# A change to a kernel

A Trainium2 kernel in Tile for eight cores. Each change is traced through the code before it is run; then its result is given, and at the end why.

## The inputs

From the reference program:

~~~python
D_MODEL = 1024
BATCH = 1
SEQ = 512
DEPTH = 2
DEC_BATCH = 1
DEC_SEQ = 512
PAST_LEN = 128
HEAD_DIM = 128
N_MEM = 256
MEM_HEADS = 4
MEM_WIDTH = MEM_HEADS * HEAD_DIM
DIL_GROUPS = ((128, 1), (512, 4), (2048, 16))
DIL_HEADS = 8
DIL_WIDTH = DIL_HEADS * HEAD_DIM
GLA_HEADS = 4
GLA_DK = D_MODEL // 2 // GLA_HEADS
GLA_DV = D_MODEL // GLA_HEADS
GLA_KW = GLA_HEADS * GLA_DK
GLA_VW = GLA_HEADS * GLA_DV
GLA_RANK = 16
GLA_TAU = 16.0
GLA_CHUNK = 64
BRANCH_A = DIL_WIDTH + MEM_WIDTH
BRANCH_B = GLA_VW + MEM_WIDTH
IN_A = 3 * len(DIL_GROUPS) * DIL_WIDTH + MEM_WIDTH + BRANCH_A
IN_B = 2 * GLA_KW + GLA_VW + 2 * GLA_RANK + MEM_WIDTH + BRANCH_B
N_A = (DEPTH + 1) // 2
N_B = DEPTH // 2
EPS = 1e-6
NEG = -1e30
kernel_name = 'hybrid_dilated_gla_memory_encoder'
F32 = jnp.float32
_drawn_inputs = setup_float32
def setup_float32(seed: int = 0) -> dict:
    key = jax.random.key(0)
    ks = jax.random.split(key, 24)
    def w(k, shape, fan_in):
        return jax.random.normal(k, shape, F32) * (fan_in ** -0.5)
    def gain(k, shape):
        return 1.0 + 0.02 * jax.random.normal(k, shape, F32)
    return {
        'x_prompt': jax.random.normal(ks[0], (BATCH, SEQ, D_MODEL), F32),
        'x_sample': jax.random.normal(ks[1], (DEC_BATCH, DEC_SEQ, D_MODEL), F32),
        'mem_prompt': jax.random.normal(ks[2], (BATCH, N_MEM, D_MODEL), F32),
        'mem_sample': jax.random.normal(ks[3], (DEC_BATCH, N_MEM, D_MODEL), F32),
        'a_ln': gain(ks[4], (N_A, D_MODEL)),
        'a_win': w(ks[5], (N_A, D_MODEL, IN_A), D_MODEL),
        'a_mln': gain(ks[6], (N_A, D_MODEL)),
        'a_wmem': w(ks[7], (N_A, D_MODEL, 2 * MEM_WIDTH), D_MODEL),
        'a_wout': w(ks[8], (N_A, BRANCH_A, D_MODEL), BRANCH_A),
        'b_ln': gain(ks[9], (N_B, D_MODEL)),
        'b_win': w(ks[10], (N_B, D_MODEL, IN_B), D_MODEL),
        'b_wg_f': w(ks[11], (N_B, GLA_RANK, GLA_KW), GLA_RANK),
        'b_bg_f': 0.1 * jax.random.normal(ks[12], (N_B, GLA_KW), F32),
        'b_wg_b': w(ks[13], (N_B, GLA_RANK, GLA_KW), GLA_RANK),
        'b_bg_b': 0.1 * jax.random.normal(ks[14], (N_B, GLA_KW), F32),
        'b_onorm': gain(ks[15], (N_B, GLA_DV)),
        'b_mln': gain(ks[16], (N_B, D_MODEL)),
        'b_wmem': w(ks[17], (N_B, D_MODEL, 2 * MEM_WIDTH), D_MODEL),
        'b_wout': w(ks[18], (N_B, BRANCH_B, D_MODEL), BRANCH_B),
        'lnf': gain(ks[19], (D_MODEL,)),
    }
def setup_float32(seed=0):
    import zlib
    import numpy as np
    out = dict(_drawn_inputs(seed))
    spreads = {}
    factors = {'a_ln': 8.0,
     'a_mln': 8.0,
     'b_ln': 3.149,
     'b_bg_f': 4.2,
     'b_bg_b': 11.96,
     'b_onorm': 55.752,
     'b_mln': 23.995,
     'lnf': 8.049}
    for name, (base, spread) in spreads.items():
        noise = np.random.default_rng([zlib.crc32(name.encode()), seed]).standard_normal(out[name].shape)
        drawn = base * np.exp(spread * noise) if base else spread * noise
        out[name] = __import__('jax').numpy.asarray(drawn.astype(out[name].dtype))
    for name, factor in factors.items():
        out[name] = (out[name] * factor).astype(out[name].dtype)
    return out
def setup_inputs():
    return {k: jnp.asarray(v).astype(jnp.bfloat16) for k, v in setup_float32(0).items()}
~~~

## The kernel

This version passes the check below. Parts that the changes do not touch are left out, as marked.

~~~python
import numpy as np
from concourse import bass, mybir
from concourse.libnrt import (
    PhysicalAddress,
    get_dma_mask_from_physical,
    logical_to_physical_core_id,
)
AF = mybir.ActivationFunctionType
OP = mybir.AluOpType
AX = mybir.AxisListType
ET = mybir.EngineType
F32 = mybir.dt.float32
F16 = mybir.dt.float16
BF16 = mybir.dt.bfloat16
D = 1024
EPS = 1e-6
INVS = 128.0 ** -0.5
def input_shard_spec():
    return {}
def _tables():
    u = np.arange(128)
    d1 = np.zeros((128, 4, 512), np.float32)
# ... lines 23 to 38 left out
PLAN = """
    pv2 gf ms0 ms1 ma0 mp0 mx0 mg0 ma1 mT0 ve2 d03 mE0 q3 tt03 ex03 d02 mp1 sg0 tt02 qe3 mg1 nr03 ex02
    mx1 q0 th0 nr02 sl0 t02 qe0 mT1 pe02 qm mE1 q5 qme mk qe5 d00 mke d01 tt00 q4 tt01 dist2 m1 pv3 qe4
    mr mx sgm ve3 mrc mn o02 thm q1 mu02 slm t03 qe1 q2 ex00 ex01 nr00 pe03 sg1 nr01 qe2 t00 th1 d11
# ... lines 43 to 46 left out
ON_DVE = """
    m2e mE0 qe1 qe2 qe4 qme
"""
def _phys(arm):
    me = arm.logical % 8
    base = arm.logical - me
    par = arm.node_id_4 & 1
    return me, [
        logical_to_physical_core_id(base + i, par, trn_type="TRN2") for i in range(8)
    ]
def _engines(ps, pd, taken, count):
    free = get_dma_mask_from_physical(ps, pd) & ~taken
    es = [e for e in range(16) if free >> e & 1][:count]
    assert len(es) == count
    return sum(1 << e for e in es)
def _transfer(pd, mask, sem, src, dst):
    pa = PhysicalAddress.from_phys(pd)
    return bass.RemoteDMATransfer(
        dma_engine_mask=mask,
        srcs=[bass.Src(src)],
        dsts=[bass.Dst(dst, rid=pa.rid, pnc=pa.pnc, write_sem=sem)],
    )
CHIP = [list(range(8))]
def _group_send(tc, cc, parts):
    for arm in tc.SwitchCoreId([ET.Pool], n=256):
        me, phys = _phys(arm)
        g0 = me - me % 4
        for sem, src_of, dst in parts:
            taken, tr = 0, []
            for j in range(4):
                m = _engines(phys[me], phys[g0 + j], taken, 4)
                taken |= m
                tr.append(_transfer(phys[g0 + j], m, sem.sem, src_of(j), dst(me % 4)))
            cc.remote_dma_fused(tr)
def kernel(tc, ins, outs):
    nc = tc.nc
    V, S, P, T = nc.vector, nc.scalar, nc.gpsimd, nc.tensor
# ... lines 84 to 92 left out
    with ExitStack() as st:
        cp = st.enter_context(tc.sbuf_pool(name="const", bufs=1))
        wp = st.enter_context(tc.sbuf_pool(name="work", bufs=2))
        r1 = st.enter_context(tc.sbuf_pool(name="r1", bufs=1, reuse_waits="tile"))
        r2 = st.enter_context(tc.sbuf_pool(name="r2", bufs=1))
        K = 1024
        p_z = st.enter_context(tc.psum_pool(name="pz", bufs=2))
        p_s = st.enter_context(tc.psum_pool(name="ps", bufs=2))
        p_t = st.enter_context(tc.psum_pool(name="pt", bufs=1))
        p_o = st.enter_context(tc.psum_pool(name="po", bufs=1))
        def zp():
            return p_z.tile([128, 512], F32, name="zp")
        def zp16():
            return p_z.tile([128, 8, 128], F16, name="zp")
        id32 = r1.tile([128, 128], F32, name="id32", offset=20 * K)
        nc.scalar.dma_start(out=id32[:], in_=id32_d[:, :])
        gsb = cp.tile([128, 4, 8], BF16, name="gsb")
        gain = lambda n: ins[n][0].rearrange("(p k) -> p k", k=8)
        nc.scalar.dma_start(out=gsb[:, 0, :], in_=gain("a_ln"))
        wz = cp.tile([128, 512], BF16, name="wz")
        V.memset(wz[:], 0.0)
        wa = cp.tile([128, 1], F32, name="wa")
        S.activation(wa[:], wz[:, 0:1], AF.Exp)
        pid = nc.sync.partition_id()
        rr = nc.sync.snap(pid % 4)
        xt = r1.tile([128, 4, D], BF16, name="xt", offset=0)
        mt = cp.tile([128, 2, D], BF16, name="mt", tag="mt")
        xres = cp.tile([128, D], BF16, name="xres")
        for arm in tc.SwitchCoreId([ET.SP], n=256):
            me, _ = _phys(arm)
            xs = ins["x_prompt" if me < 4 else "x_sample"][0]
            xv = xs.rearrange("(u r) d -> u r d", r=4)
            for r in range(4):
                nc.sync.dma_start(out=xt[:, r, :], in_=xv[:, r, :])
        gf = cp.tile([128, 4, 8], F32, name="gf")
        V.tensor_copy(gf[:, 0, :], gsb[:, 0, :])
        id16 = cp.tile([128, 128], F16, name="id16")
        V.tensor_copy(id16[:], id32[:])
        idb = cp.tile([128, 128], BF16, name="idb")
        V.tensor_copy(idb[:], id32[:])
        def wview(w):
            return w.rearrange("(p k) n -> p k n", k=8)
        awin = wview(ins["a_win"][0])
        bwin = wview(ins["b_win"][0])
        wv = cp.tile([128, 8, 3, 256], BF16, name="wv", tag="wv")
        wqk = cp.tile([128, 6, 8, 256], BF16, name="wqk", tag="wqk")
        wg = cp.tile([128, 8, 256], BF16, name="wg", tag="wg")
        wqm = cp.tile([128, 8, 128], BF16, name="wqm", tag="wqm")
        wgm = cp.tile([128, 8, 128], BF16, name="wgm")
        def ld(out, in_):
            nc.sync.dma_start(out=out, in_=in_)
        wmem = {}
        def load_mem(nm):
            t = cp.tile([128, 8, 2, 128], BF16, name=f"w{nm}")
            v = wview(ins[nm][0])
            for c in range(2):
                ld(t[:, :, c, :], v[:, :, bass.ds(rr * 128 + 512 * c, 128)])
            wmem[nm] = t
        slope = cp.tile([128, 2], F32, name="slope")
        dist = cp.tile([128, 4, 768], BF16, name="dist", tag="dist")
        wblr = cp.tile([128, 8, 32], BF16, name="wblr")
        wbvg = cp.tile([128, 8, 512], BF16, name="wbvg")
        wbm = cp.tile([128, 8, 2, 128], BF16, name="wbm")
        wgate = cp.tile([32, 2, 128], BF16, name="wgate")
        P.memset(wgate[:], 0.0)
        bgb = cp.tile([128, 2], BF16, name="bgb")
        onb = cp.tile([128, 256], BF16, name="onb")
        lnfb = cp.tile([128, D], BF16, name="lnfb")
        mk = cp.tile([128, 2, 128], F32, name="mk")
        with tc.manual_schedule(engines={ET.SP}):
# ... lines 163 to 204 left out
            wbq = cp.tile([128, 8, 2, 128], BF16, name="wbq", tag="mt")
            for c in range(2):
                ld(wbq[:, :, c, :], bwin[:, :, bass.ds(rr * 128 + 512 * c, 128)])
        bgf = cp.tile([128, 2], F32, name="bgf")
        flip = [0]
        def evac(out, in_, scale=None, eng=None):
            flip[0] ^= 1
            if (flip[0] if eng is None else eng == "v"):
                if scale is None:
                    V.tensor_copy(out, in_)
                else:
                    V.tensor_scalar(out, in_, scale, None, OP.mult)
            else:
                if scale is None:
                    S.copy(out, in_)
                else:
                    S.activation(out, in_, AF.Copy, scale=scale)
        nhalf = cp.tile([128, 4], F32, name="nhalf")
        V.memset(nhalf[:], -0.5)
        epst = cp.tile([128, 1], F32, name="epst")
        V.memset(epst[:], EPS)
        sq_junk = cp.tile([128, D], BF16, name="sqj")
        sq_junk2 = cp.tile([128, D], BF16, name="sqj2", tag="h2s")
        def rstd_of(rs, ms):
            V.tensor_scalar(rs, ms, EPS, None, OP.add)
            P.tensor_tensor(rs, rs, nhalf[:, 0 : rs.shape[1]], OP.pow)
        def rstd_act(rs, ms, bias):
            S.activation(rs, ms, AF.Sqrt, bias=bias)
            return V.reciprocal(rs, rs)
        def gain_mul(out, ps, gi, k0, k1):
            V.tensor_tensor(
                out, ps, gf[:, gi, k0:k1].unsqueeze(2).to_broadcast([128, k1 - k0, 128]),
                OP.mult)
        hT = r2.tile([128, 8, 512], F16, name="hT", offset=0)
        vA = cp.tile([128, 4, 3, 256], F16, name="vA", tag="vA")
        def v_mm(ps, r, a, b):
            for k in range(8):
                T.matmul(
                    ps[:, 256 * a : 256 * b], hT[:, k, 128 * r : 128 * r + 128],
                    wv[:, k, a:b, :], start=k == 0, stop=k == 7,
                )
        def v_evac(ps, r):
            evac(vA[:, r, :, :], ps[:, 0:768].rearrange("p (g c) -> p g c", c=256), eng="s")
        def proj_v(r):
            ps = p_s.tile([128, 1024], F32, name="sc")
            v_mm(ps, r, 0, 2)
            v_mm(ps, r, 2, 3)
            v_evac(ps, r)
        def x_T():
            wps = p_s.tile([128, 1024], F32, name="sc")
            for i in range(11):
                T.matmul(wps[:, 0:512], wz[:, 0:128], wz[:], start=True, stop=True)
            ss = [cp.tile([128, 1], F32, name=f"ssx{r}") for r in range(4)]
            rs = [cp.tile([128, 1], F32, name=f"rsx{r}") for r in range(4)]
            ss3 = cp.tile([128, 1], F32, name="ssx3b")
            xh = [r1.tile([128, 128, 8], F16, name=f"xhx{r}", offset=(8 + 2 * r) * K)
                  for r in range(4)]
            ps = {}
            def rstd(r):
                rstd_of(rs[r][:], ss[r][:])
            def scale(r):
                V.tensor_scalar(xh[r][:], xt[:, r, :].rearrange("t (p k) -> t p k", k=8),
                                rs[r][:], None, OP.mult)
            def tr(r):
                ps[r] = (zp16(), (p_t, p_o)[r % 2].tile([128, 8, 128], F16, name=("pt", "ov")[r % 2]))
                for k in range(8):
                    T.transpose(ps[r][k > 4][:, k, :], xh[r][:, :, k], id16[:])
            def out(r):
                o = slice(128 * r, 128 * r + 128)
                gain_mul(hT[:, 0:5, o], ps[r][0][:, 0:5, :], 0, 0, 5)
                for k in range(5, 8):
                    S.activation(hT[:, k, o], ps[r][1][:, k, :], AF.Copy,
                                 scale=gf[:, 0, k : k + 1])
            with tc.manual_schedule(engines={ET.DVE, ET.Activation, ET.Pool}):
                for r in range(3):
                    S.activation(sq_junk[:], xt[:, r, :], AF.Square, scale=1.0 / 32,
                                 accum_out=ss[r][:])
                rstd(0)
                scale(0)
                tr(0)
                rstd(1)
                V.scalar_tensor_tensor(sq_junk2[:, 0:512], xt[:, 3, 0:512], 1.0 / 1024, xt[:, 3, 0:512],
                                       OP.mult, OP.mult, accum_out=ss3[:])
                S.activation(sq_junk[:, 512:1024], xt[:, 3, 512:1024], AF.Square, scale=1.0 / 32,
                             accum_out=ss[3][:])
                scale(1)
                tr(1)
                rstd(2)
                out(0)
                V.tensor_scalar(rs[3][:], ss[3][:], ss3[:], EPS, OP.add, OP.add)
                P.tensor_tensor(rs[3][:], rs[3][:], nhalf[:, 0:1], OP.pow)
                scale(2)
                out(1)
                pv = p_s.tile([128, 1024], F32, name="sc")
                v_mm(pv, 0, 0, 1)
                tr(2)
                scale(3)
                tr(3)
                out(2)
                out(3)
            v_mm(pv, 0, 1, 2)
            v_mm(pv, 0, 2, 3)
            v_evac(pv, 0)
        hmT = r2.tile([128, 8, 256], F16, name="hmT", offset=8 * K)
        wmg = [cp.tile([128, 8, 2, 128], F16, name="wmga"),
               r2.tile([128, 8, 2, 128], F16, name="wmgb", offset=12 * K)]
        def mem_gain(l, w):
            P.tensor_tensor(
                wmg[l][:].rearrange("p k c e -> p k (c e)"), w[:].rearrange("p k c e -> p k (c e)"),
                gf[:, 2 * l + 1, :].unsqueeze(2).to_broadcast([128, 8, 256]), OP.mult)
        grow = cp.tile([128, D], BF16, name="grow")
        ld(grow[:], ins["b_ln"][0:1, :].to_broadcast([128, D]))
        def projT(w_of_k, n_out, rhs_of_k, ps=None):
            ps = zp() if ps is None else ps
            for k in range(8):
                T.matmul(ps[0:n_out, :], w_of_k(k), rhs_of_k(k), start=k == 0, stop=k == 7)
            return ps
        def dist_scale(f):
            V.tensor_scalar(dist[:], dist[:], f, None, OP.mult)
        yb = [cp.tile([128, 4, 128], BF16, name=f"yb{i}", tag=f"yb{i}") for i in range(3)]
        yr = [cp.tile([128, 4, 128], BF16, name=f"yr{i}", tag=f"yr{i}") for i in range(3)]
        qk = {}
        def proj_qk(hh, i, eng=None):
            ps = projT(
                lambda k: wqk[:, i, k, 128 * hh : 128 * hh + 128], 128,
                lambda k: hT[:, k, :],
            )
            t = cp.tile([128, 512], F16, name=f"qk{hh}{i}", tag=f"qk{hh}{i}")
            evac(t[:], ps[:], -INVS if i % 2 == 0 else None, eng)
            qk[hh, i] = t
        def silu_mm(w_of_k, rhs, nm, ps=None):
            ps = projT(w_of_k, 128, rhs, ps)
            th = wp.tile([128, 512], F32, name="th")
            S.activation(th[:], ps[:], AF.Tanh, scale=0.5)
            return ps, th, nm
        def silu_mul(ps, th, nm):
            sg = cp.tile([128, 512], F32, name=nm, tag=nm)
            V.scalar_tensor_tensor(sg[:], th[:], 1.0, ps[:], OP.add, OP.mult)
            return sg
        def silu_gate(*a):
            return silu_mul(*silu_mm(*a))
        hTk = lambda k: hT[:, k, :]
        def d_score(hh, r):
            sl = slice(128 * r, 128 * r + 128)
            sc = p_s.tile([128, 1024], F32, name="sc")
            T.matmul(sc[:, 0:512], qk[hh, 0][:, sl], qk[hh, 1][:], start=True, stop=True)
            for i in range(2):
                o = 512 + 128 * i
                T.matmul(sc[:, o : o + 128], qk[hh, 2 + 2 * i][:, sl],
                         qk[hh, 3 + 2 * i][:, sl], start=True, stop=True)
            return sc
        def d_bias(r, sc):
            sb = wp.tile([128, 768], F32, name="sb")
            nm = wp.tile([128, 1], F32, name="nm", bufs=4)
            V.tensor_tensor_reduce(sb[:], dist[:, r, :], sc[:, 0:768], 1.0, 3e38, OP.add, OP.min,
                                   nm[:])
            return sb, nm
        def d_exp(sb, nm):
            pr = wp.tile([128, 768], F16, name="pr")
            L = wp.tile([128, 1], F32, name="L", bufs=4)
            S.activation(pr[:], sb[:], AF.Exp, bias=nm[:], scale=-1.0, accum_out=L[:])
            return pr, L
        def d_norm(pr, L):
            rl = wp.tile([128, 1], F32, name="rl", bufs=4)
            V.reciprocal(rl[:], L[:])
            V.tensor_scalar(pr[:], pr[:], rl[:], 0.5, OP.mult, OP.mult)
        def d_T(pr):
            pt = p_t.tile([128, 1024], F16, name="pt")
            for b in range(6):
                T.transpose(pt[:, 128 * b : 128 * b + 128], pr[:, 128 * b : 128 * b + 128],
                            id16[:])
            return pt
        def d_out(hh, r, pts):
            ov = p_o.tile([128, 512], F32, name="ov")
            hs = slice(128 * hh, 128 * hh + 128)
            vs = [vA[:, rk, 0, hs] for rk in range(4)] + [vA[:, r, 1, hs], vA[:, r, 2, hs]]
            for b in range(6):
                T.matmul(ov[:, 0:128], vs[b], pts[:, 128 * b : 128 * b + 128],
                         start=b == 0, stop=b == 5)
            return ov
        def d_gate(r, ov, sg, dst):
            V.tensor_tensor(
                dst[:, :, r::4],
                ov[:, 0:128].rearrange("p (j x) -> p j x", j=4),
                sg[:, 128 * r : 128 * r + 128].rearrange("p (j x) -> p j x", j=4), OP.mult,
            )
        def mem_k_mm(l, ps=None):
            w = wmg[l]
            ps = zp() if ps is None else ps
            for k in range(8):
                T.matmul(ps[:, 0:256], w[:, k, 0, :], hmT[:, k, :], start=k == 0,
                         stop=k == 7)
            return ps
        def mem_v_mm(l, ps=None):
            w = wmg[l]
            ps = zp() if ps is None else ps
            for t in range(2):
                for k in range(8):
                    T.matmul(ps[:, 128 * t : 128 * t + 128],
                             hmT[:, k, 128 * t : 128 * t + 128], w[:, k, 1, :],
                             start=k == 0, stop=k == 7)
            return ps
        def m1_s(qT, kT):
            sc = p_s.tile([128, 1024], F32, name="sc")
            for i in range(4):
                T.matmul(sc[:, 256 * i : 256 * i + 256], qT[:, 128 * i : 128 * i + 128],
                         kT[:], start=True, stop=True)
            return sc
        def m1_max(sc):
            nm = wp.tile([128, 4], F32, name="nmm")
            V.tensor_reduce(nm[:], sc[:].rearrange("p (i m) -> p i m", i=4), AX.X, OP.max,
                            negate=True)
            return nm
        def m1_exp(sc, nm):
            pr = wp.tile([128, 4, 256], F16, name="prm", bufs=1)
            L = wp.tile([128, 4], F32, name="Lm")
            for i in range(4):
                S.activation(pr[:, i, :], sc[:, 256 * i : 256 * i + 256], AF.Exp,
                             bias=nm[:, i : i + 1], accum_out=L[:, i : i + 1])
            return pr, L
        def m1_rec(L):
            rl = wp.tile([128, 4], F32, name="rlm")
            V.reciprocal(rl[:], L[:])
            return rl
        def m1_scale(pr, rl):
            for i in range(4):
                P.tensor_scalar(pr[:, i, :], pr[:, i, :], rl[:, i : i + 1], 0.5, OP.mult,
                                OP.mult)
        def m2_T(pr):
            pt = p_t.tile([128, 1024], F16, name="pt")
            for i in range(4):
                for t in range(2):
                    T.transpose(pt[:, 128 * (4 * t + i) : 128 * (4 * t + i) + 128],
                                pr[:, i, 128 * t : 128 * t + 128], id16[:])
            return pt
        def m2(pr):
            pt = m2_T(pr)
            pts = wp.tile([128, 1024], F16, name="ptsm", bufs=1)
            evac(pts[:], pt[:], eng="s")
            return pts
        def m3_mm(pts, vm, ov=None):
            ov = p_o.tile([128, 512], F32, name="ov") if ov is None else ov
            for t in range(2):
                T.matmul(ov[:], vm[:, t, :], pts[:, 512 * t : 512 * t + 512], start=t == 0,
                         stop=t == 1)
            return ov
        def send(src_of, out, slot, nm):
            with tc.collective(replica_groups=CHIP, shared_outs=[out[:]], sems=1,
                               stream=nm) as cc:
                _group_send(tc, cc, [(cc.sems[0], src_of, slot)])
                cc.wait_inc(cc.sems[0], 16, acquire=[out[:]])
        def emit_a(ov, sgm):
            for r in range(4):
                V.tensor_tensor(
                    yb[2][:, :, r::4],
                    ov[:, 128 * r : 128 * r + 128].rearrange("p (j x) -> p j x", j=4),
                    sgm[:, 128 * r : 128 * r + 128].rearrange("p (j x) -> p j x", j=4),
                    OP.mult,
                )
        hs = [slice(0, 512), slice(512, 1024)]
        def nodep(later, first):
            for x in later:
                tc.declare_no_dep(x.ins, first.ins, reason="they use different PSUM banks")
        pc = [slice(0, 512), slice(512, 768), slice(768, 1024)]
        def out_res(xp, p, *res):
            for n, x in enumerate(res):
                T.matmul(xp[p], idb[:], x[:, pc[p]], start=n == 0, stop=False)
        def out_early(xp, p, blocks, wo):
            for l, row in blocks:
                T.matmul(xp[p], l, wo[:, row, pc[p]], start=False, stop=False)
        def out_late(xp, blocks, wo, gain, xg, nm):
            ss = cp.tile([128, 3], F32, name=f"sso{nm}")
            rs = cp.tile([128, 1], F32, name=f"rso{nm}")
            done = []
            for p in range(3):
                mm = [T.matmul(xp[p], l, wo[:, row, pc[p]], start=False,
                               stop=n == len(blocks) - 1) for n, (l, row) in enumerate(blocks)]
                sq = S.activation(sq_junk[:, pc[p]], xp[p], AF.Square, scale=1.0 / 32,
                                  accum_out=ss[:, p : p + 1])
                if p == 2:
                    V.tensor_scalar(ss[:, 0:1], ss[:, 0:1], ss[:, 1:2], EPS, OP.add, OP.add)
                gm = V.tensor_tensor(xg[:, pc[p]], xp[p], gain[:, pc[p]], OP.mult)
                if p == 1:
                    nodep(mm + [gm], done[0])
                    nodep(mm + [sq], done[1])
                done = [sq, gm]
            rstd_act(rs[:], ss[:, 2:3], ss[:, 0:1])
            return rs
        with tc.manual_schedule(engines={ET.PE}):
            x_T()
            woa = r1.tile([128, 12, D], BF16, name="woa", offset=0)
            ld(woa[:], ins["a_wout"][0].rearrange("(b p) n -> p b n", p=128))
            ysend = lambda i: send(lambda j: yb[i][:, j, :], yr[i], lambda m: yr[i][:, m, :],
                                   f"y{i}")
            man = st.enter_context(ExitStack())
            man.enter_context(tc.manual_schedule(engines={ET.DVE, ET.Activation, ET.Pool}))
            proj_v(1)
            for i in range(6):
                proj_qk(0, i, "vs"[i % 2])
                if i == 1:
                    dist_scale(slope[:, 0:1])
            on_dve = set(ON_DVE.split())
            X, ops = {}, {}
            def ev(n, out, in_, scale=None):
                evac(out, in_, scale, "v" if n in on_dve else "s")
            def proj_op(n, w_of_k):
                def f():
                    X[n] = projT(w_of_k, 128, hTk)
                ops[n] = f
            def gate_ops(i, n, w_of_k):
                proj_op(n, w_of_k)
                def tanh():
                    X["t" + n] = wp.tile([128, 512], F32, name="th")
                    S.activation(X["t" + n][:], X[n][:], AF.Tanh, scale=0.5)
                def mul():
                    X["s" + n] = silu_mul(X[n], X["t" + n], n)
                ops["th" + i], ops["sl" + i] = tanh, mul
            gate_ops("0", "sg0", lambda k: wg[:, k, 0:128])
            gate_ops("1", "sg1", lambda k: wg[:, k, 128:256])
            gate_ops("m", "sgm", lambda k: wgm[:, k, :])
            ops["gf"] = lambda: V.tensor_copy(gf[:, 1:4, :], gsb[:, 1:4, :])
            def v_ops(r):
                def mm():
                    X["pv", r] = p_s.tile([128, 1024], F32, name="sc")
                    v_mm(X["pv", r], r, 0, 2)
                    v_mm(X["pv", r], r, 2, 3)
                ops[f"pv{r}"] = mm
                ops[f"ve{r}"] = lambda: ev(
                    f"ve{r}", vA[:, r, :, :], X["pv", r][:, 0:768].rearrange("p (g c) -> p g c", c=256))
            for r in (2, 3):
                v_ops(r)
            def qk_ops(i):
                proj_op(f"q{i}", lambda k: wqk[:, i, k, 128:256])
                def e():
                    t = qk[1, i] = cp.tile([128, 512], F16, name=f"qk1{i}", tag=f"qk1{i}")
                    ev(f"qe{i}", t[:], X[f"q{i}"][:], -INVS if i % 2 == 0 else None)
                ops[f"qe{i}"] = e
# ... lines 542 to 544 left out
            def mem_ops(i):
                def sq():
                    X["ss", i] = cp.tile([128, 1], F32, name=f"ssm{i}")
                    X["rs", i] = cp.tile([128, 1], F32, name=f"rsm{i}")
                    S.activation(sq_junk[:], mt[:, i, :], AF.Square, scale=1.0 / 32,
                                 accum_out=X["ss", i][:])
                def scale():
                    t = X["mh", i] = cp.tile([128, 128, 8], F16, name=f"xhm{i}", tag=("h2s", "yrG")[i])
                    V.tensor_scalar(t[:], mt[:, i, :].rearrange("t (p k) -> t p k", k=8), X["rs", i][:],
                                    None, OP.mult)
                def tr():
                    X["mT", i] = zp16()
                    for k in range(8):
                        T.transpose(X["mT", i][:, k, :], X["mh", i][:, :, k], id16[:])
                ops[f"ms{i}"], ops[f"mx{i}"], ops[f"mT{i}"] = sq, scale, tr
                ops[f"ma{i}"] = lambda: V.tensor_scalar(X["rs", i][:], X["ss", i][:], EPS, None, OP.add)
                ops[f"mp{i}"] = lambda: P.tensor_tensor(X["rs", i][:], X["rs", i][:], nhalf[:, 0:1], OP.pow)
                ops[f"mE{i}"] = lambda: ev(f"mE{i}", hmT[:, :, 128 * i : 128 * i + 128], X["mT", i][:])
                ops[f"mg{i}"] = lambda: mem_gain(i, wmem[("a_wmem", "b_wmem")[i]])
# ... lines 564 to 566 left out
            qmA = cp.tile([128, 512], F16, name="qmA")
            kT_a = cp.tile([128, 256], F16, name="kT0")
            vm_a = cp.tile([128, 2, 128], F16, name="vm0")
            ops["qme"] = lambda: ev("qme", qmA[:], X["qm"][:], INVS)
            def put(k, f):
                def g():
                    X[k] = f()
                return g
# ... lines 575 to 584 left out
            def m2e():
                X["pts"] = wp.tile([128, 1024], F16, name="ptsm", bufs=1)
                ev("m2e", X["pts"][:], X["m2"][:])
# ... lines 588 to 590 left out
            def d_ops(h, r):
# ... lines 592 to 597 left out
                def pe():
                    X["p" + n] = wp.tile([128, 768], F16, name="pts")
                    ev("pe" + n, X["p" + n][:], X["t" + n][:, 0:768])
# ... lines 601 to 606 left out
            def res():
                xo = p_s.tile([128, 1024], F32, name="sc")
                X["xp"] = [xo[:, 0:512], xo[:, 512:768]]
                out_res(X["xp"], 0, xres)
                out_res(X["xp"], 1, xres)
            ops["res"] = res
            def early(i, half):
                blocks = [(yr[0][:, s, :], 2 * s) for s in range(4)] if i == 0 else [
                    (yr[2][:, s, :], 8 + s) for s in range(4)]
                def f():
                    if half == 0:
                        out_early(X["xp"], 0, blocks, woa)
                        return
                    if len(X["xp"]) == 2:
                        X["xp"].append(p_t.tile([128, 512], F32, name="pt")[:, 0:256])
                        out_res(X["xp"], 2, xres)
                    for p in (1, 2):
                        out_early(X["xp"], p, blocks, woa)
                return f
            for i in (0, 2):
# ... lines 627 to 629 left out
            for n in PLAN.split():
                ops[n]()
            xp = X["xp"]
            wob = cp.tile([128, 12, D], BF16, name="wob", tag="wqk")
            ld(wob[:], ins["b_wout"][0].rearrange("(b p) n -> p b n", p=128))
            xg = cp.tile([128, D], F32, name="xg", tag="wa_wmem")
            S.activation(sq_junk[:, 0:1], epst[:], AF.Sqrt)
            rs2 = out_late(xp, [(yr[1][:, s, :], 2 * s + 1) for s in range(4)], woa, grow,
                           xg, "a")
            kt = r1.tile([128, 2, 4, 4, 128], BF16, name="kt", offset=0)
            P.memset(kt[:], 0.0)
            xh2 = cp.tile([128, 128, 8], F16, name="xh2", tag="dist")
            xgv = xg[:].rearrange("t (p k) -> t p k", k=8)
            V.tensor_scalar(xh2[:, 0:80, :], xgv[:, 0:80, :], rs2[:], None, OP.mult)
            S.activation(xh2[:, 80:128, :], xgv[:, 80:128, :], AF.Copy, scale=rs2[:])
            h2s_ = cp.tile([128, 8, 128], F16, name="h2s", tag="h2s")
            h2s = [h2s_[:, 0:4, :], h2s_[:, 4:8, :]]
            h2T_ = cp.tile([128, 2, 4, 4, 128], F16, name="h2T", tag="wv")
            h2T = [h2T_[:, i, :, :, :] for i in range(2)]
            for i in range(2):
                ps = zp16()
                for k in range(4):
                    T.transpose(ps[:, k, :], xh2[:, :, 4 * i + k], id16[:])
                (V.tensor_copy, S.copy)[i](h2s[i], ps[:, 0:4, :])
            with tc.collective(replica_groups=CHIP, shared_outs=[h2T_[:]], sems=2, stream="h") as cc:
# ... lines 655 to 660 left out
            psk = mem_k_mm(1, p_o.tile([128, 512], F32, name="ov"))
            psv = mem_v_mm(1, p_s.tile([128, 1024], F32, name="sc"))
            kT_b = cp.tile([128, 256], F16, name="kT1")
            evac(kT_b[:], psk[:, 0:256], eng="v")
            x2 = cp.tile([128, 2, D], BF16, name="x2", tag="wg")
            for p in (2, 0, 1):
                S.copy(x2[:, 0, pc[p]], xp[p])
            for p in (2, 0, 1):
                V.tensor_tensor(x2[:, 1, pc[p]], xp[p], x2[:, 0, pc[p]], OP.subtract)
            vm_b = cp.tile([128, 2, 128], F16, name="vm1")
            evac(vm_b[:], psv[:, 0:256].rearrange("p (t e) -> p t e", t=2), eng="s")
            S.activation(sq_junk[:, 0:1], epst[:], AF.Exp)
            qB = cp.tile([128, 512], BF16, name="qB", tag="qk00")
            kB = cp.tile([128, 512], BF16, name="kB", tag="qk01")
            qmB = cp.tile([128, 512], F16, name="qmB", tag="qk02")
            lrT = cp.tile([32, 512], F16, name="lrT", tag="qk04")
            ab = r1.tile([128, 2, 512], F32, name="ab", offset=8 * K)
            mn = r1.tile([128, 2, 512], F32, name="mn", offset=12 * K)
            sgo = r1.tile([128, 4, 256], F32, name="sgo", offset=16 * K)
            ex = r1.tile([128, 2, 512], F32, name="ex", offset=20 * K)
            Pf = cp.tile([128, 512], F32, name="Pf")
            Pb = cp.tile([128, 544], F32, name="Pb")
            tab = cp.tile([128, 2, 90], F32, name="tab")
            eq = cp.tile([128, 2, 512], BF16, name="eq", tag="sg0")
            ek = cp.tile([128, 2, 512], F32, name="ek", tag="dist")
            qt = cp.tile([128, 2, 512], BF16, name="qt", tag="sg1")
            k0 = cp.tile([128, 2, 512], F32, name="k0", tag="vA")
            qin = cp.tile([128, 2, 384], BF16, name="qin")
            kin = cp.tile([128, 2, 384], BF16, name="kin")
            kc = cp.tile([128, 2, 3, 128], BF16, name="kc")
            vB = cp.tile([128, 4, 256], BF16, name="vB")
            Sb = cp.tile([128, 2, 3, 256], BF16, name="Sb")
            att = cp.tile([128, 2, 512], BF16, name="att", tag="sgm")
            onf = cp.tile([128, 256], F32, name="onf", tag="qk03")
            ybM = cp.tile([128, 4, 128], BF16, name="ybM", tag="yb0")
            yrM = cp.tile([128, 4, 128], BF16, name="yrM", tag="yr0")
            ybG = cp.tile([128, 4, 2, 128], BF16, name="ybG", tag="wqm")
            yrG = cp.tile([128, 4, 2, 128], BF16, name="yrG", tag="yrG")
            sso = cp.tile([128, 4], F32, name="ssg")
            rso = cp.tile([128, 4], F32, name="rsg")
            yg = cp.tile([128, 4, 256], BF16, name="yg", tag="h2s")
            P.memset(Pb[:, 0:1], 0.0)
            V.tensor_scalar(onf[:], onb[:], 0.5, None, OP.mult)
            V.tensor_copy(bgf[:], bgb[:])
            man.close()
# ... lines 706 to 733 left out
            def exps(d):
                S.activation(ek[:, d, :], ex[:, d, :], AF.Exp, scale=-1.0 / 16)
                S.activation(eq[:, d, :], ex[:, d, :], AF.Exp, scale=1.0 / 16)
                S.activation(tab[:, d, :], tab[:, d, :], AF.Exp, scale=1.0 / 16)
            k0v = k0[:].rearrange("p d (c s i) -> p d c s i", s=4, i=32)
            def kt_mul(d, a):
                s0, s1 = (0, a + 1) if d == 0 else (a, 4)
                (P if s1 - s0 == 1 else V).tensor_tensor(
                    kt[:, d, a, :, 32 * s0 : 32 * s1].rearrange("p c (s i) -> p c s i", i=32),
                    k0v[:, d, :, s0:s1, :],
                    F4(d)[:, :, a, s0:s1].unsqueeze(3).to_broadcast([128, 4, s1 - s0, 32]), OP.mult)
            s12 = lambda ap: ap.unsqueeze(2).to_broadcast([128, 12, 32])
            def decayed(d, between=None):
                qs, ks = (slice(128, 512), slice(0, 384)) if d == 0 else (slice(0, 384), slice(128, 512))
                V.tensor_tensor(k0[:, d, :], ek[:, d, :], kB[:], OP.mult)
                V.tensor_tensor(qt[:, d, :], eq[:, d, :], qB[:], OP.mult)
                V.tensor_tensor(s32(kin[:, d, :]), s32(k0[:, d, ks]), s12(gk(d)), OP.mult)
                if between is not None:
                    between()
                for a in (0, 1, 2, 3) if d == 0 else (3, 0, 1, 2):
                    kt_mul(d, a)
                P.tensor_tensor(s32(qin[:, d, :]), s32(qt[:, d, qs]), s12(gq(d)), OP.mult)
            def kin_T(d):
                pt = p_t.tile([128, 1024], BF16, name="pt")
                for c in range(3):
                    T.transpose(pt[:, 128 * c : 128 * c + 128], kin[:, d, 128 * c : 128 * c + 128], idb[:])
                S.copy(kc[:, d, :, :], pt[:, 0:384].rearrange("p (c i) -> p c i", c=3))
            def val_mm(c, ps=None, a=0, b=8):
                ps = zp() if ps is None else ps
                for k in range(a, b):
                    T.matmul(ps[:], h2T[k // 4][:, c, k % 4, :], wbvg[:, k, :], start=k == 0, stop=k == 7)
                return c, ps
            gcp = []
            def val_out(c, ps):
                if not gcp:
                    gcp.append(r1.tile([128, 4, 256], F32, name="gcp", offset=8 * K))
                S.copy(vB[:, c, :], ps[:, 0:256])
                S.activation(sgo[:, c, :], ps[:, 256:512], AF.Tanh, scale=0.5)
                S.copy(gcp[0][:, c, :], ps[:, 256:512])
            def val_gate(c):
                V.scalar_tensor_tensor(sgo[:, c, :], sgo[:, c, :], 1.0, gcp[0][:, c, :], OP.add, OP.mult)
                P.tensor_tensor(sgo[:, c, :], sgo[:, c, :], onf[:], OP.mult)
            def state_mm(ps, o, d, step):
                c = step if d == 0 else 2 - step
                T.matmul(ps[:, o : o + 256], kc[:, d, c, :], vB[:, c + d, :], start=True, stop=True)
                return ps[:, o : o + 256]
            def state_add(d, step, new):
                i = step - 1 if d == 0 else 2 - step
                V.scalar_tensor_tensor(Sb[:, d, step, :], Sb[:, d, step - 1, :], dcy(d)[:, i : i + 1],
                                       new, OP.mult, OP.add)
            scs = {}
            def intra_mm(d):
                sc = scs[d] = p_o.tile([128, 512], F32, name="ov")
                for c in range(4):
                    for a in range(4):
                        o = 128 * c + 32 * a
                        T.matmul(sc[:, o : o + 32], kt[:, d, a, c, :], qt[:, d, o : o + 32],
                                 start=True, stop=True)
            def intra_mask(d):
                V.tensor_tensor(
                    att[:, d, :].rearrange("p (c i) -> p c i", c=4),
                    scs[d][:].rearrange("p (c i) -> p c i", c=4),
                    mk[:, d, :].unsqueeze(1).to_broadcast([128, 4, 128]), OP.mult)
            def chunk_in(c, fwd=True, bwd=True, local=True):
                o = og[c]
                if local:
                    for d in range(2):
                        T.matmul(o, att[:, d, 128 * c : 128 * c + 128], vB[:, c, :], start=d == 0, stop=False)
                if fwd and c > 0:
                    T.matmul(o, qin[:, 0, 128 * (c - 1) : 128 * c], Sb[:, 0, c - 1, :], start=False,
                             stop=c == 3)
                if bwd and c < 3:
                    T.matmul(o, qin[:, 1, 128 * c : 128 * c + 128], Sb[:, 1, 2 - c, :], start=False, stop=True)
            dg = cp.tile([128, 4, 128], BF16, name="dg")
            def chunk_sq(c):
                i = pairs[0].index(c) if c in pairs[0] else 2 + pairs[1].index(c)
                S.activation(sq_junk[:, 0:256], og[c], AF.Square, scale=1.0 / 16,
                             accum_out=sso[:, i : i + 1])
            def pair_rs(p):
                rstd_act(rso[:, 2 * p : 2 * p + 2], sso[:, 2 * p : 2 * p + 2], epst[:])
            def gate(c):
                V.tensor_tensor(yg[:, c, :], og[c], sgo[:, c, :], OP.mult)
            def pair_gate(p):
                for c in pairs[p]:
                    gate(c)
            def pair_diag(p):
                for i, c in enumerate(pairs[p]):
                    V.tensor_scalar(dg[:, c, :], idb[:], rso[:, 2 * p + i : 2 * p + i + 1], None, OP.mult)
            def chunk_T(ps, c):
                return [
                    T.matmul(ps[:, b, :], yg[:, c, 128 * b : 128 * b + 128], dg[:, c, :],
                             start=True, stop=True) for b in range(2)]
            def emit_b(ov):
                V.tensor_tensor(ybM[:], ov[:].rearrange("p (j t) -> p j t", j=4),
                                sgmb[:].rearrange("p (j t) -> p j t", j=4), OP.mult)
            with tc.manual_schedule(engines={ET.DVE, ET.Activation, ET.Pool}):
# ... lines 830 to 837 left out
                xo = p_s.tile([128, 1024], F32, name="sc")
# ... lines 839 to 842 left out
                lg = [p_o.tile([128, 512], F32, name="ov"), p_t.tile([128, 512], F32, name="pt")]
# ... lines 844 to 885 left out
                sgmb_ = silu_mm(lambda k: wbm[:, k, 1, :], h2k, "sgmb",
                                p_s.tile([128, 512], F32, name="sc"))
# ... lines 888 to 894 left out
                ptm = wp.tile([128, 1024], F16, name="ptsm", bufs=1)
# ... lines 896 to 899 left out
                pz = p_s.tile([128, 1024], F32, name="sc")
# ... lines 901 to 912 left out
                pw = p_t.tile([128, 512], F32, name="pt")
# ... lines 914 to 919 left out
                og = {1: p_o.tile([128, 512], F32, name="ov")[:, 0:256]}
# ... lines 921 to 929 left out
                xp.append(p_t.tile([128, 512], F32, name="pt")[:, 0:256])
# ... lines 931 to 943 left out
                pt = p_o.tile([128, 512], F32, name="ov")[:].rearrange(
# ... lines 945 to 948 left out
                pq = p_s.tile([128, 2, 4, 128], F32, name="sc")
# ... lines 950 to 955 left out
            ob = cp.tile([128, D], BF16, name="ob", tag="sg0")
            fin = r2.tile([128, 8, D], BF16, name="fin", offset=0)
            xl = cp.tile([128, D], F32, name="xl", tag="wa_wmem")
# ... lines 959 to 1001 left out
~~~

## The check

Each version is built for the chip and then run in the instruction-level simulator with its race detector on. The run must end, and the outputs must be finite and agree with the reference within bounds. A version can fail by a data race, a semaphore race, a deadlock, NaN or inf, wrong values, a read of memory that it has not written, or a refusal by the build. The simulator fills memory that was never written with NaN and refuses most reads of bytes that still belong to an earlier tile. Tile gives a tile its slot at its first write; tiles of one tag take their slots in the order in which the code first writes them, while other ready work may be reordered; a deadlock over slots is found when the kernel is built.

## Change 1, to the kernel above

~~~diff
--- before.py
+++ after.py
@@ -112,7 +112,7 @@
         wz = cp.tile([128, 512], BF16, name="wz")
         V.memset(wz[:], 0.0)
         wa = cp.tile([128, 1], F32, name="wa")
-        S.activation(wa[:], wz[:, 0:1], AF.Exp)
+        S.activation(wa[:], wz[:, 0:1], AF.Sqrt)
         pid = nc.sync.partition_id()
         rr = nc.sync.snap(pid % 4)
         xt = r1.tile([128, 4, D], BF16, name="xt", offset=0)
@@ -254,57 +254,72 @@
             wps = p_s.tile([128, 1024], F32, name="sc")
             for i in range(11):
                 T.matmul(wps[:, 0:512], wz[:, 0:128], wz[:], start=True, stop=True)
-            ss = [cp.tile([128, 1], F32, name=f"ssx{r}") for r in range(4)]
-            rs = [cp.tile([128, 1], F32, name=f"rsx{r}") for r in range(4)]
-            ss3 = cp.tile([128, 1], F32, name="ssx3b")
-            xh = [r1.tile([128, 128, 8], F16, name=f"xhx{r}", offset=(8 + 2 * r) * K)
-                  for r in range(4)]
+            col = lambda n: [cp.tile([128, 1], F32, name=f"{n}{r}") for r in range(4)]
+            ssa, ssb, rs = col("ssx"), col("ssy"), col("rsx")
+            dgx = [cp.tile([128, 128], BF16, name=f"dgx{r}") for r in range(4)]
             ps = {}
-            def rstd(r):
-                rstd_of(rs[r][:], ss[r][:])
-            def scale(r):
-                V.tensor_scalar(xh[r][:], xt[:, r, :].rearrange("t (p k) -> t p k", k=8),
-                                rs[r][:], None, OP.mult)
+            def sq_s(r):
+                S.activation(sq_junk[:, 0:512], xt[:, r, 0:512], AF.Square, scale=1.0 / 32,
+                             accum_out=ssa[r][:])
+            def sq_v(r):
+                V.scalar_tensor_tensor(sq_junk2[:, 0:512], xt[:, r, 512:1024], 1.0 / 1024,
+                                       xt[:, r, 512:1024], OP.mult, OP.mult, accum_out=ssb[r][:])
+                V.tensor_scalar(ssb[r][:], ssb[r][:], EPS, None, OP.add)
+            def root(r):
+                S.activation(rs[r][:], ssa[r][:], AF.Sqrt, bias=ssb[r][:])
+            def diag(r):
+                V.reciprocal(rs[r][:], rs[r][:])
+                V.tensor_scalar(dgx[r][:], idb[:], rs[r][:], None, OP.mult)
             def tr(r):
-                ps[r] = (zp16(), (p_t, p_o)[r % 2].tile([128, 8, 128], F16, name=("pt", "ov")[r % 2]))
+                ps[r] = (zp(), (p_t, p_o)[r % 2].tile([128, 512], F32, name=("pt", "ov")[r % 2]))
+                x = xt[:, r, :].rearrange("t (p k) -> t p k", k=8)
                 for k in range(8):
-                    T.transpose(ps[r][k > 4][:, k, :], xh[r][:, :, k], id16[:])
-            def out(r):
-                o = slice(128 * r, 128 * r + 128)
-                gain_mul(hT[:, 0:5, o], ps[r][0][:, 0:5, :], 0, 0, 5)
-                for k in range(5, 8):
-                    S.activation(hT[:, k, o], ps[r][1][:, k, :], AF.Copy,
-                                 scale=gf[:, 0, k : k + 1])
+                    T.matmul(ps[r][k // 4][:, 128 * (k % 4) : 128 * (k % 4) + 128], x[:, :, k],
+                             dgx[r][:], start=True, stop=True)
+            def out_v(r):
+                gain_mul(hT[:, 0:4, 128 * r : 128 * r + 128],
+                         ps[r][0][:].rearrange("p (k t) -> p k t", k=4), 0, 0, 4)
+            def out_s(r):
+                for k in range(4):
+                    S.activation(hT[:, 4 + k, 128 * r : 128 * r + 128],
+                                 ps[r][1][:, 128 * k : 128 * k + 128], AF.Copy,
+                                 scale=gf[:, 0, 4 + k : 5 + k])
             with tc.manual_schedule(engines={ET.DVE, ET.Activation, ET.Pool}):
                 for r in range(3):
-                    S.activation(sq_junk[:], xt[:, r, :], AF.Square, scale=1.0 / 32,
-                                 accum_out=ss[r][:])
-                rstd(0)
-                scale(0)
+                    sq_s(r)
+                    root(r)
+                sq_v(0)
+                sq_v(1)
+                diag(0)
                 tr(0)
-                rstd(1)
-                V.scalar_tensor_tensor(sq_junk2[:, 0:512], xt[:, 3, 0:512], 1.0 / 1024, xt[:, 3, 0:512],
-                                       OP.mult, OP.mult, accum_out=ss3[:])
-                S.activation(sq_junk[:, 512:1024], xt[:, 3, 512:1024], AF.Square, scale=1.0 / 32,
-                             accum_out=ss[3][:])
-                scale(1)
+                sq_v(2)
+                diag(1)
                 tr(1)
-                rstd(2)
-                out(0)
-                V.tensor_scalar(rs[3][:], ss[3][:], ss3[:], EPS, OP.add, OP.add)
-                P.tensor_tensor(rs[3][:], rs[3][:], nhalf[:, 0:1], OP.pow)
-                scale(2)
-                out(1)
-                pv = p_s.tile([128, 1024], F32, name="sc")
-                v_mm(pv, 0, 0, 1)
+                out_v(0)
+                out_s(0)
+                diag(2)
                 tr(2)
-                scale(3)
+                sq_s(3)
+                sq_v(3)
+                root(3)
+                pv = [p_s.tile([128, 1024], F32, name="sc") for i in range(2)]
+                v_mm(pv[0], 0, 0, 1)
+                out_v(1)
+                out_s(1)
+                diag(3)
                 tr(3)
-                out(2)
-                out(3)
-            v_mm(pv, 0, 1, 2)
-            v_mm(pv, 0, 2, 3)
-            v_evac(pv, 0)
+                out_v(2)
+                out_s(2)
+                v_mm(pv[0], 0, 1, 2)
+                v_mm(pv[1], 1, 0, 1)
+                v_mm(pv[0], 0, 2, 3)
+                out_v(3)
+                out_s(3)
+                S.activation(sq_junk[:, 0:1], epst[:], AF.Exp)
+                v_evac(pv[0], 0)
+                v_mm(pv[1], 1, 1, 2)
+                v_mm(pv[1], 1, 2, 3)
+                v_evac(pv[1], 1)
         hmT = r2.tile([128, 8, 256], F16, name="hmT", offset=8 * K)
         wmg = [cp.tile([128, 8, 2, 128], F16, name="wmga"),
                r2.tile([128, 8, 2, 128], F16, name="wmgb", offset=12 * K)]
@@ -481,8 +496,10 @@
                                stop=n == len(blocks) - 1) for n, (l, row) in enumerate(blocks)]
                 sq = S.activation(sq_junk[:, pc[p]], xp[p], AF.Square, scale=1.0 / 32,
                                   accum_out=ss[:, p : p + 1])
-                if p == 2:
+                if p == 1:
                     V.tensor_scalar(ss[:, 0:1], ss[:, 0:1], ss[:, 1:2], EPS, OP.add, OP.add)
+                if p == 2 and nm == "a":
+                    break
                 gm = V.tensor_tensor(xg[:, pc[p]], xp[p], gain[:, pc[p]], OP.mult)
                 if p == 1:
                     nodep(mm + [gm], done[0])
@@ -498,7 +515,6 @@
                                    f"y{i}")
             man = st.enter_context(ExitStack())
             man.enter_context(tc.manual_schedule(engines={ET.DVE, ET.Activation, ET.Pool}))
-            proj_v(1)
             for i in range(6):
                 proj_qk(0, i, "vs"[i % 2])
                 if i == 1:
@@ -640,8 +656,11 @@
             P.memset(kt[:], 0.0)
             xh2 = cp.tile([128, 128, 8], F16, name="xh2", tag="dist")
             xgv = xg[:].rearrange("t (p k) -> t p k", k=8)
-            V.tensor_scalar(xh2[:, 0:80, :], xgv[:, 0:80, :], rs2[:], None, OP.mult)
-            S.activation(xh2[:, 80:128, :], xgv[:, 80:128, :], AF.Copy, scale=rs2[:])
+            S.activation(xh2[:, 0:64, :], xgv[:, 0:64, :], AF.Copy, scale=rs2[:])
+            V.scalar_tensor_tensor(
+                xh2[:, 96:128, :], xp[2].rearrange("t (p k) -> t p k", k=8), rs2[:],
+                grow[:, pc[2]].rearrange("t (p k) -> t p k", k=8), OP.mult, OP.mult)
+            V.tensor_scalar(xh2[:, 64:96, :], xgv[:, 64:96, :], rs2[:], None, OP.mult)
             h2s_ = cp.tile([128, 8, 128], F16, name="h2s", tag="h2s")
             h2s = [h2s_[:, 0:4, :], h2s_[:, 4:8, :]]
             h2T_ = cp.tile([128, 2, 4, 4, 128], F16, name="h2T", tag="wv")
~~~

### Trace

1. The diff, hunk by hunk.
- Warm-up: `wa` is activated with Sqrt in place of Exp.
- `x_T`: removes `xhx0..3` (r1, 8K to 16K), `ss3` and the Pool pow path. Adds columns `ssx`, `ssy`, `rsx` and `dgx0..3` (BF16, 256 bytes each per partition). The transposes become matmuls against diagonals, with F32 PSUM tiles under tags zp, pt and ov. Two `sc` tiles serve `pv[0]` and `pv[1]`.
- `out_late`: the sum of `ss[:, 0:1]` and `ss[:, 1:2]` moves to p = 1. For "a", the loop breaks at p = 2 before `gm`.
- `proj_v(1)` is removed.
- `xh2`: three writers, one of them reading `xp[2]` and `grow`.

2. Warm-up. `wa` reads `wz[:, 0:1]`, which is zero after the memset, and Sqrt of 0 is finite. `wa` only brings in a table set. Table loads are placed by the compiler back end, as the Trainium skill states on its ScalarE page, so the later Exp and Tanh are served. Closed.

3. `tr(r)` operands. `x[:, :, k]` is [128 t, 128 p] in BF16 with a stride of 8, and `dgx[r]` is a BF16 diagonal. The product lhsT.T @ rhs gives [p, t] = x[t, 8p+k] * rs[t], which is the layout `hT[:, k, t]` needs. For k = 0..3 the output goes to columns 0..511 of the zp tile; for k = 4..7 it goes to columns 0..511 of pt or ov. Each is 512 F32, one bank. Four starts in one bank are harmless: each block is one complete matmul, and `first_mm` clears bits rather than data (the skill's PSUM page).

4. Slots of the zp and pt/ov tags. tr(0) takes zp slot 0 and pt; tr(1) takes zp slot 1 and ov; tr(2) needs zp slot 0 and pt again. Their readers `out_v(0)` and `out_s(0)` stand before `tr(2)`. tr(3) needs zp slot 1 and ov, whose readers `out_v(1)` and `out_s(1)` stand before `tr(3)`. No cycle.

5. `sc` slots. `wps` takes one of the two, and its eleven matmuls come first. `pv[0]` takes the other, and `pv[1]` takes the slot of `wps` once those matmuls finish. `v_mm(pv[0], 0, 0, 1)` follows both `out_v(0)` and `out_s(0)`, so all eight k of `hT` for r = 0 are written. `v_mm(pv[1], 1, 0, 1)` follows `out_v(1)` and `out_s(1)`. Columns 0:256, 256:512 and 512:768 of `pv[1]` are filled before `v_evac(pv[1], 1)`, which replaces `proj_v(1)`. Closed.

6. The norm columns: who writes each before its first read? `ssa[r]` is the accumulator of `sq_s(r)`. `ssb[r]` is written only by `sq_v(r)`, through `accum_out=ssb[r][:]` and then the EPS add. `rs[r]` is written by `root(r)`: `S.activation(rs[r][:], ssa[r][:], AF.Sqrt, bias=ssb[r][:])`. So `root(r)` reads `ssb[r]`.

7. The first trips of the loop, in code order:
- r = 0: `sq_s(0)` writes `ssa[0]`; `root(0)` reads `ssa[0]` and `ssb[0]`.
- r = 1: `sq_s(1)`, then `root(1)` reads `ssb[1]`.
- r = 2: `sq_s(2)`, then `root(2)` reads `ssb[2]`.
- Only after the loop come `sq_v(0)` and `sq_v(1)`. `sq_v(2)` comes after `tr(0)`.

Does anything write `ssb[0]` before `root(0)`? `col("ssy")` only calls `cp.tile`, which writes nothing, and no memset names these tiles. The name `ssy` is new.

8. Could the tracking still put `sq_v(0)` ahead of `root(0)`? Dependencies come from the access history as instructions are traced. At `root(0)` the history of `ssb[0]` holds no write, so no read-after-write edge exists. When `sq_v(0)` is traced later, it gets a write-after-read edge behind `root(0)`. Activation is also in the `manual_schedule` list, so `root(0)` keeps its place in that queue as coded. The wanted order is therefore not merely unguarded but reversed. The tile also gets its slot at its first write, in `sq_v(0)`, which comes after the read. The read at `root(0)` hits bytes that `ssy0` never received. The same holds for r = 1 and r = 2.

9. r = 3 as a contrast: `sq_s(3)`, `sq_v(3)`, `root(3)` stand in that order, so `ssb[3]` is written before its read. Only the first three trips are wrong.

10. `out_late`. At p = 1 the add reads `ss[:, 0:1]` and `ss[:, 1:2]`, both accumulated by then; `rstd_act` then takes `ss[:, 2:3]` with that bias. The no-dep lines at p = 1 concern `xp[0]` and `xp[1]`, columns 0:512 and 512:768 of one tile, hence different banks. After the break, `xg[:, 768:1024]` is unwritten. Is it read? `xgv[:, 0:64]` covers columns 0..511 and `xgv[:, 64:96]` covers 512..767. Rows 96:128 come from `xp[2]`, 32 × 8 = 256 columns, times `rs2` and `grow[:, 768:1024]`. That instruction has one PSUM tensor input and SBUF output, which is legal on VectorE. Later copies of `xp[2]` only read it, and same-bank pairs of two engines are serialized. Closed.

11. Space. `dgx` adds 1 KiB and the columns add little; the total cannot be formed from the printed lines.

12. Weighing. One fault stands: `root(0)`, `root(1)` and `root(2)` read `ssy0`, `ssy1` and `ssy2` before any write, on every schedule, since both code order and the recorded dependency fix it. It lies at the start of the kernel, ahead of any output. The expected failure is a read of never-written memory. If the read were let through, NaN would be the next symptom; a refusal by the builder for a tile without a slot is a lesser possibility.

Verdict before the run: it reads memory that it has not written, or goes out of bounds (chance of passing: 3 in 100).

### Result

The version read memory that it had not written, or went out of bounds.

~~~text
concourse.bass_interp.WorkerFailure: Worker process crashed during simulation: 1 (exit code 1), 2 (exit code 1), 3 (exit code 1), 4 (exit code 1), 5 (exit code 1), 6 (exit code 1), 7 (exit code 1), 8 (exit code 1)
Worker 1 raised RuntimeError: Attempt to read data for sbuf tensor ssy0_1770 (id: 55) accessed memory that's uninitialized
(The other workers' errors are in this exception's `raised`, and on stderr.)
~~~

## Trying a fix

Steps 6 to 8 of the trace found this fault: the message's `ssy0_1770`, read on worker 1, is `ssb[0]`, the bias of `root(0)`. The repair must put `sq_v(r)` before `root(r)` for r = 0, 1 and 2, in code order.

~~~diff
--- before.py
+++ after.py
@@ -286,12 +286,13 @@
                                  scale=gf[:, 0, 4 + k : 5 + k])
             with tc.manual_schedule(engines={ET.DVE, ET.Activation, ET.Pool}):
-                for r in range(3):
+                for r in range(2):
                     sq_s(r)
+                    sq_v(r)
                     root(r)
-                sq_v(0)
-                sq_v(1)
+                sq_s(2)
                 diag(0)
                 tr(0)
                 sq_v(2)
+                root(2)
                 diag(1)
                 tr(1)
~~~

Each `root(r)` now follows both of its writers, so a true read-after-write edge is recorded. The order on each single engine stays as in the change, and the waits across engines all point backwards, so no deadlock is added. No tile is added. The remaining risk was hidden before: the BF16 diagonal `dgx` rounds the norm factor, and the outputs' bounds have not yet been tested with it. Chance of passing: 88 in 100.

The patched version gave wrong values.

~~~text
AssertionError: relative error 7.745578e-02 > 2e-2
assert 0.07745577863935758 < 0.02
~~~

### A second try, on top of the first

The first fault is gone: no read of unwritten memory remains, and the relative error 7.745578e-02 against 2e-2 is one that it hid. The likely source is `dgx`, which the change made BF16: `V.tensor_scalar(dgx[r][:], idb[:], rs[r][:], None, OP.mult)` rounds a factor near 1 by up to about 0.2 to 0.4 percent. The kernel before scaled with `rs` in F32. This error is common to a whole token. `a_ln` carries a factor 8, so scores spread by about 8 * 8 = 64; a score of 200 moves by some 0.4 to 0.8 before the exponential. The repair must keep the diagonal matmul but carry the lost part of `rs`. A second BF16 diagonal of the remainder, added in PSUM, leaves about 2^-17. F16 alone would gain only a factor 8.

~~~diff
--- before.py
+++ after.py
@@ -258,4 +258,5 @@
             ssa, ssb, rs = col("ssx"), col("ssy"), col("rsx")
             dgx = [cp.tile([128, 128], BF16, name=f"dgx{r}") for r in range(4)]
+            dgl = [r1.tile([128, 128], BF16, name=f"dgl{r}", offset=(8 + r) * K) for r in range(4)]
             ps = {}
             def sq_s(r):
@@ -271,10 +272,12 @@
                 V.reciprocal(rs[r][:], rs[r][:])
                 V.tensor_scalar(dgx[r][:], idb[:], rs[r][:], None, OP.mult)
+                V.scalar_tensor_tensor(dgl[r][:], idb[:], rs[r][:], dgx[r][:], OP.mult, OP.subtract)
             def tr(r):
                 ps[r] = (zp(), (p_t, p_o)[r % 2].tile([128, 512], F32, name=("pt", "ov")[r % 2]))
                 x = xt[:, r, :].rearrange("t (p k) -> t p k", k=8)
                 for k in range(8):
-                    T.matmul(ps[r][k // 4][:, 128 * (k % 4) : 128 * (k % 4) + 128], x[:, :, k],
-                             dgx[r][:], start=True, stop=True)
+                    o = ps[r][k // 4][:, 128 * (k % 4) : 128 * (k % 4) + 128]
+                    T.matmul(o, x[:, :, k], dgx[r][:], start=True, stop=False)
+                    T.matmul(o, x[:, :, k], dgl[r][:], start=False, stop=True)
             def out_v(r):
                 gain_mul(hT[:, 0:4, 128 * r : 128 * r + 128],
~~~

The two diagonals together hold `rs` closely enough that only the F16 rounding of `hT` remains, less than in the passing kernel. Each pair of matmuls is one closed group, so later starts in its bank do no harm. `dgl` lies in the 8K to 12K of `r1` that `xhx` left, so `cp` does not grow, and `woa` waits for its last readers. The risk is a different source of the wrong values. Chance of passing: 85 in 100.

The patched version passed the check.

The pass confirms the second diagnosis as far as one patch can: with the remainder diagonal `dgl` added, the values agree. No run split the error by source or tried F16 alone. Both patches cure their faults. The diagonal matmuls stay; the second patch gives up their single pass, with 32 more matmuls and four more Vector instructions. The version was not run on a chip. The `out_late` and `xh2` hunks pass, but no run tested them alone.

## Why change 1 failed

The first fault falls under a rule of the language of Tile: dependencies follow the traced access history, so a later write cannot feed an earlier read. Before the change, every column that entered a norm in `x_T` was written ahead of its reader in the code.

The second fault falls under a rule of arithmetic, drawn from the printed factors and dtypes. A scale shared by a whole token multiplies all its scores alike, so its rounding does not average out as that of single elements does, and the exponential turns the shift of a large score into a relative error. Before the change, `rs` entered as an F32 scalar operand, and only the scaled elements were rounded, each on its own, to F16.

A chip would be harmed by the first fault (not run): the code makes the bias whatever bytes lie there, so the normalisation of rows r = 0 to 2 would be wrong unless those bytes happened to hold the right sums.

The trace in hindsight. The forecast of the failure was right, and steps 7 and 8 decided it. Step 1 is false in one detail: it lists `ssx` and `rsx` as added, but both names stood in the kernel before; of the columns only `ssy` is new. Step 12 counts one fault where there were two. Step 3 is right about the layout but never weighs the BF16 rounding of `dgx`, which showed only once the first fault was gone. Step 12 also left a builder refusal open; the build went through and the simulator refused the read. The patched version keeps the diagonal matmuls, the slots and the `out_late` and `xh2` changes of steps 3, 4, 5 and 10, and it passes, so what those steps closed holds there. Step 11 left its total open; the patched version fits.

To carry over. When a change adds an operand or moves a reader or a writer, as where it splits one accumulated sum into two parts, list for each loop trip the writer of every operand, the `bias=` included, and check that it stands in the code before the reader. When a scale moves from an F32 scalar into a matmul operand, check also what its new dtype rounds away and what amplifies the loss.
